# A change to a kernel

A Trainium2 kernel in raw Bass. Each change is traced through the code before it is run; then its result is given, and at the end why.

## The inputs

From the reference program:

~~~python
D_MODEL = 1024
BATCH = 1
SEQ = 256
DEPTH = 4
GRID_W = 64
CTX_LEN = 256
N_MIXERS = 3
N_CONV_LAYERS = (DEPTH + 2) // 3
N_SSM_LAYERS = (DEPTH + 1) // 3
N_ATTN_LAYERS = DEPTH // 3
DEEPNORM_ALPHA = (2 * DEPTH) ** 0.25
DEEPNORM_BETA = (8 * DEPTH) ** -0.25
LN_EPS = 1e-5
RMS_EPS = 1e-6
CONV_WIDTH = 31
SSM_D_INNER = 2 * D_MODEL
SSM_HEAD_DIM = 64
SSM_HEADS = SSM_D_INNER // SSM_HEAD_DIM
SSM_GROUPS = 8
SSM_HPG = SSM_HEADS // SSM_GROUPS
SSM_STATE = 128
SSM_CONV_WIDTH = 5
SSM_CHUNK = 128
SSM_BC = SSM_GROUPS * SSM_STATE
SSM_XBC = SSM_D_INNER + 2 * SSM_BC
SSM_IN = SSM_D_INNER + SSM_XBC + 2 * SSM_HEADS
ATTN_HEAD_DIM = 64
ATTN_HEADS = D_MODEL // ATTN_HEAD_DIM
ATTN_KV_HEADS = 4
ATTN_Q_PER_KV = ATTN_HEADS // ATTN_KV_HEADS
ATTN_QKV = (ATTN_HEADS + 2 * ATTN_KV_HEADS) * ATTN_HEAD_DIM
ATTN_BLOCK = 128
ROPE_THETA = 10000.0
FFN_HIDDEN = -(-8 * D_MODEL // (3 * 256)) * 256
F32 = jnp.float32
kernel_name = "hybrid_conv_ssd_gqa_diffusion_trunk"
~~~

The reference program's inputs, by name, type and shape:

~~~text
x: float32 [1, 256, 1024]
c: float32 [1, 1024]
ctx: float32 [1, 256, 1024]
c_ctx: float32 [1024]
ada_w: float32 [4, 1024, 6144]
ada_b: float32 [4, 6144]
ln_mix_g: float32 [4, 1024]
ln_mix_b: float32 [4, 1024]
ln_ffn_g: float32 [4, 1024]
ln_ffn_b: float32 [4, 1024]
ffn_w1: float32 [4, 1024, 2816]
ffn_w3: float32 [4, 1024, 2816]
ffn_w2: float32 [4, 2816, 1024]
conv_pw1_w: float32 [2, 1024, 2048]
conv_pw1_b: float32 [2, 2048]
conv_dw_w: float32 [2, 31, 1024]
conv_dw_b: float32 [2, 1024]
conv_norm_g: float32 [2, 1024]
conv_norm_b: float32 [2, 1024]
conv_pw2_w: float32 [2, 1024, 1024]
conv_pw2_b: float32 [2, 1024]
ssm_in_w: float32 [1, 1024, 6208]
ssm_conv_w: float32 [1, 5, 4096]
ssm_conv_b: float32 [1, 4096]
ssm_a_log: float32 [1, 64]
ssm_dt_bias: float32 [1, 64]
ssm_d: float32 [1, 32]
ssm_norm_g: float32 [1, 2048]
ssm_out_w: float32 [1, 2048, 1024]
attn_qkv_w: float32 [1, 1024, 1536]
attn_q_norm: float32 [1, 64]
attn_k_norm: float32 [1, 64]
attn_out_w: float32 [1, 1024, 1024]
~~~

## The kernel

This version passes the check below. Parts that the changes do not touch are left out, as marked.

~~~python
from contextlib import ExitStack
import numpy as np
import concourse.bass as bass
from concourse import mybir
F32 = mybir.dt.float32
F32R = mybir.dt.float32r
ALU = mybir.AluOpType
ACT = mybir.ActivationFunctionType
P = 128
D = 1024
KT = D // P
SEG = 256
N = 2 * SEG
DEPTH = 4
MIX, FFN = 0, 1
ALPHA = (2 * DEPTH) ** 0.25
# ... lines 17 to 21 left out
HT = FH // P
FG = HT // 2
DI = 2 * D
GROUPS = 8
HPG = 4
HD = 64
CW = 5
XW = SEG + CW - 1
CH = 128
NC = N // CH
PE_TAPS = {0: 9, 3: 11}
CONV_LAYERS, SSM_LAYER, ATTN_LAYER = (0, 3), 1, 2
# ... lines 34 to 37 left out
FFN_UNITS = 4 * FG + 2 * FG
def mix_base(L):
    return sum(MIXER_UNITS[i] + FFN_UNITS for i in range(L))
def ffn_base(L):
    return mix_base(L) + MIXER_UNITS[L]
UNITS = ffn_base(DEPTH - 1) + FFN_UNITS
NORMS = [("conv", 0), (MIX, 0), (FFN, 0), (MIX, 1), (FFN, 1), (MIX, 2), (FFN, 2), ("conv", 3), (MIX, 3), (FFN, 3)]
OPERANDS = [((MIX, 0), 8), (("conv", 0), 8), ((FFN, 0), 8), ((MIX, 1), 8), (("ssm", 1), 16), ((FFN, 1), 8), ((MIX, 2), 8),
            (("attn", 2), 8), ((FFN, 2), 8), ((MIX, 3), 8), (("conv", 3), 8), ((FFN, 3), 8)]
X_BASE = {key: sum(n for _, n in OPERANDS[:i]) for i, (key, _) in enumerate(OPERANDS)}
# ... lines 48 to 59 left out
PAR, NPAR = params()
CST = {"ident": 0, "mask_f": 128, "mask_b": 256, "rot": 384, "headmean": 512, "cos": 640, "sin": 896, "sel": 1152}
NCST = 1154
def program(nc, xT, condT, par_d, cst_d, adaw, wstream, out_d, layers=DEPTH):
    root = ExitStack()
    with root:
        def sb(name, shape, dt=F32, scope=root):
            return scope.enter_context(nc.sbuf_tensor(name, shape, dt))
        def sem(name):
            return root.enter_context(nc.semaphore(name))
        h = sb("h", [P, KT, N])
        xh = sb("xh", [P, KT, N], F32R)
        xl = sb("xl", [P, KT, N], F32R)
# ... lines 73 to 76 left out
        cst = sb("cst_sb", [P, NCST])
        condraw = sb("condraw", [P, KT, 2])
# ... lines 79 to 85 stand in the diff
        adarow = rs
        credit = sb("credit", [P, 4])
        bank = [root.enter_context(nc.psum_tensor(f"bank{i}", [P, N], F32)) for i in range(8)]
# ... lines 89 to 92 left out
        with ExitStack() as s:
# ... lines 94 to 97 left out
            cacc = sb("cacc", [P, 2, N], F32, s)
            cz = sb("cz", [P, KT * N], F32, s)
# ... lines 100 to 134 left out
        h_landed = sem("h_landed")
# ... lines 136 to 142 left out
        cond_ready = sem("cond_ready")
        x_ready = sem("x_ready")
# ... lines 145 to 156 stand in the diff
        pair_done = {L: sem(f"pair_done{L}") for L in range(layers)}
        gate_done = {L: sem(f"gate_done{L}") for L in range(layers)}
        hid_ready = {L: sem(f"hid_ready{L}") for L in range(layers)}
        cpair_free = {L: sem(f"cpair_free{L}") for L in CONV_LAYERS}
        diag_ready = {L: sem(f"diag_ready{L}") for L in CONV_LAYERS}
        taps_done = {L: sem(f"taps_done{L}") for L in CONV_LAYERS}
        cpair_done = {L: sem(f"cpair_done{L}") for L in CONV_LAYERS}
        cgate_done = {L: sem(f"cgate_done{L}") for L in CONV_LAYERS}
# ... lines 165 to 218 left out
        def segs(L):
            return (0, 1) if L < ATTN_LAYER else (1,)
        def first(L):
            return segs(L)[0] * SEG
        def tok(L):
            return slice(first(L), N)
        WIDE = ffn_base(ATTN_LAYER)
        def ring(n):
            return 2 if n < WIDE else 4
# ... lines 228 to 233 left out
        def col(name, k, width=1):
            at = PAR[name][0]
            return par[:, at + k:at + k + width]
        def modc(L, m, k, c):
            at = (m * KT + k) * 2 + c
            return mod[:, L % 2, at:at + 1]
        def half(a):
            return a.rearrange("p (s t) -> p s t", s=2)
        def lname(which):
            return ("mix", "ffn")[which]
# ... lines 244 to 246 left out
        def _(sp):
            sp.dma_start(par[:, :], par_d).then_inc(par_landed, 16)
            sp.dma_start(condraw[:, :, :], condT).then_inc(par_landed, 16)
            sp.dma_start(cst[:, :], cst_d).then_inc(par_landed, 16)
            sp.dma_start(h[:, :, :], xT).then_inc(h_landed, 16)
            def load(n, slot, split=None):
                if split is not None:
                    sp.wait_ge(split_ready, split)
                sp.dma_start(raw[:, slot, :], wstream[n, :, :]).then_inc(raw_landed[slot], 16)
# ... lines 256 to 258 left out
            with sp.Fori(1, whole // 4) as i:
                for slot in range(4):
                    load(i * 4 + slot, slot, i * 4 + (slot - 3))
# ... lines 262 to 268 stand in the diff
                    sp.dma_start(out_d[:, k, :], h[:, k, :]).then_inc(out_landed, 16)
            sp.wait_ge(out_landed, 16 * KT)
        @block.gpsimd
        def _(pool):
            pool.memset(credit[:, 0:1], 0.0).then_inc(split_free, 2)
            def low_part(base, g=0):
                hi, lo = split_slot(base)
                pool.wait_ge(hi_ready, g * 4 + base + 1)
                pool.tensor_tensor(lo, raw[:, base % 4, :], hi.bitcast(F32), ALU.subtract).then_inc(split_ready, 1)
# ... lines 278 to 286 left out
        def _(act):
# ... lines 288 to 291 left out
            def ada_row_out(c, b):
                act.wait_ge(ada_used, c * 2 + 2)
                act.activation(adarow[:, :], bank[b][:, :], ACT.Copy).then_inc(ada_row, 1)
            def high_part(base, g=0, stride=4):
                hi, _ = split_slot(base)
# ... lines 297 to 300 left out
                act.activation(hi, raw[:, base % 4, :], ACT.Copy).then_inc(hi_ready, 1)
            def high_parts(a, b):
                b = min(b, used)
                for a, b in ((a, min(b, WIDE)), (max(a, WIDE), b)):
                    if b - a >= 8:
                        with act.Fori(0, (b - a) // 4) as i:
                            for c in range(4):
                                high_part(a + c, i)
# ... lines 309 to 344 stand in the diff
                with act.Fori(0, 4) as g:
                    for c in range(3):
                        high_part(mix_base(L) + ring(mix_base(L)) + c, g)
                    for p in range(2):
# ... lines 349 to 353 left out
                        act.activation(act_tmp[:, p, tok(L)], bank[2 * p + 1][:, tok(L)], ACT.Sigmoid,
                                       bias=par[:, bass.ds(g * 2 + (PAR[f"pw1_b{j}"][0] + KT + p), 1)]
                                       ).then_inc(cgate_done[L], 1)
                    high_part(mix_base(L) + ring(mix_base(L)) + 3, g)
                    for p in range(2):
                        act.wait_ge(cpair_free[L], g * 2 + p + 3)
                        for i in range(PE_TAPS[L]):
                            w = par[:, bass.ds(g * (2 * (TAPS + 1)) + (p * (TAPS + 1) + PAR[f"dw{j}"][0] + i), 1)]
                            ins = act.activation(diag[:, p, i, :], cst[:, 0:P], ACT.Copy, scale=w)
                        ins.then_inc(diag_ready[L], 1)
                    if L == 0:
                        for i in range(2):
                            ada_row_out(g * 2 + (EARLY + i), 6)
# ... lines 367 to 384 stand in the diff
                if L + 1 < layers:
                    c0 = CHUNKS * (L + 1)
                    if L > 0:
                        act.wait_ge(x_ready, X_BASE[FFN, L] + 1)
                        load_ada(c0, 0, None)
                        load_ada(c0, 1, None)
                with act.Fori(0, FG) as g:
# ... lines 392 to 396 left out
                    high_part(ffn_base(L) + lead + 2, g)
                    for p in range(2):
                        if p == 0:
                            act.wait_ge(pair_done[L], g + 1)
                        else:
                            act.wait_ge(split_free, unit_done(ffn_base(L) + g * 4 + 3))
                        act.wait_ge(pair_free[L], g * 2 + p + 1)
# ... lines 404 to 410 stand in the diff
                if role < 2:
                    act.activation(zs[:, role, :], bank[role][:, :], ACT.Silu).then_inc(proj_read, 1)
                else:
                    r = role - 2
                    act.activation(xraw[:, r, :, 2:2 + SEG], half(bank[r % 2][:, :]), ACT.Copy).then_inc(proj_read, 1)
            def ssm_silu(g, par, r):
                act.wait_ge(conv_done, g * 4 + r + 1)
                act.activation(xc[:, par, r, :], tmp[:, r % 2, :], ACT.Silu).then_inc(xc_ready, 1)
            def ssm_group(it, gg):
                g = it * 2 + gg
                last = isinstance(it, int) and gg == 1
# ... lines 422 to 452 left out
            def ssm_mixer():
# ... lines 454 to 484 left out
                for g in range(GROUPS):
# ... lines 486 to 493 left out
                    act.activation(rs[:, :], bank[4 + g % 2][:, :], ACT.Ln, scale=4.0, bias=col("eps_rms", 0))
                    act.drain()
# ... lines 496 to 502 stand in the diff
                act.activation(credit[:, 3:4], col("one", 0), ACT.Copy).then_inc(qkv_free, 4)
                def copy_out(g, i, to):
                    for c in range(3):
                        high_part(b + 2 + c, g)
                    for t in range(4):
# ... lines 508 to 511 left out
                        dst, src = to(i, t)
                        act.activation(dst, src, ACT.Copy).then_inc(qkv_free, 1)
# ... lines 514 to 517 left out
                def head_scales(c0, src):
# ... lines 519 to 524 left out
                    for e in range(2):
                        act.activation(rsh[:, e, :], rsh[:, e, :], ACT.Exp, scale=-0.5).then_inc(hrs_ready, 1)
# ... lines 527 to 530 left out
                def numerators(t, s):
                    act.wait_ge(mx_ready, t + 1)
                    act.activation(prob[:, s % 4, :], bank[s % 4][:, :], ACT.Exp, scale=0.125,
                                   bias=asm_[:, s % 4, 1:2], accum_out=asm_[:, s % 4, 2:3]).then_inc(ex_ready, 1)
                def steps(it, last):
                    for s in range(8):
                        if not (last and s == 7):
                            numerators(it * 8 + s + 1, s + 1)
                        act.wait_ge(ptr_done, it * 8 + s + 1)
                        act.activation(pT[:, s % 2, :], bank[4 + s % 2][:, :], ACT.Copy).then_inc(pt_ready, 1)
                numerators(0, 0)
# ... lines 542 to 548 stand in the diff
                load_ada(0, slot, None)
            act.activation(cond[:, :, 0:2], condraw[:, :, :], ACT.Silu).then_inc(cond_ready, 1)
            with act.Fori(0, EARLY) as c:
                load_ada(c + 1, 0, c * 2 + 1)
# ... lines 553 to 572 stand in the diff
                whi, wlo = split_slot(like)
                pe.wait_ge(split_ready, n + 1)
                for t in range(4):
                    if before is not None:
                        before(t)
                    for kk in range(2):
                        w = slice((kk * 4 + t) * P, (kk * 4 + t + 1) * P)
                        hi, lo = xk[kk]
                        for i, (a, b) in enumerate(((whi, hi), (wlo, hi), (whi, lo))):
                            mm = pe.matmul(banks[t][:, cols], a[:, w], b, start=start and kk == 0 and i == 0,
                                           stop=last and kk == 1 and i == 2)
                    if t == 3:
                        mm.then_inc(split_free, 1)
                    elif last and tile_done and tile_done[t] is not None:
                        mm.then_inc(tile_done[t], 1)
            def x_tiles(cols, ku):
                return [(xh[:, 2 * ku + kk, cols], xl[:, 2 * ku + kk, cols]) for kk in range(2)]
            def out_product(n0, L, operand):
# ... lines 591 to 608 stand in the diff
                    pe.wait_ge(ada_landed[s], 16 * (c + 1))
                    for k in range(4):
                        mm = pe.matmul(bank[b][32 * k:32 * k + 32, :], cond[:, 4 * s + k, :], ada[:, s, k, :],
                                       start=s == 0, stop=s == 1)
                    mm.then_inc(ada_used, 1)
            def ada_columns(c, b=5, at=0):
                pe.wait_ge(ada_row, c + 1)
                for q in range(4):
                    mm = pe.matmul(bank[b][:, bass.ds(at + 2 * q, 2)], adarow[:, q * P:(q + 1) * P],
                                   cst[:, CST["sel"]:CST["sel"] + 2], start=True, stop=True)
                mm.then_inc(ada_col, 1)
            def conv_mixer(L):
# ... lines 621 to 629 left out
                def taps(g):
                    for p in range(2):
                        pe.wait_ge(diag_ready[L], g * 2 + p + 1)
                        for i in range(PE_TAPS[L]):
                            mm = pe.matmul(half(bank[4 + p][:, :])[:, segs(L)[0]:2, :], diag[:, p, i, :],
                                           vbuf[:, p, segs(L)[0]:2, i:i + SEG], start=i == 0, stop=i == PE_TAPS[L] - 1)
                        mm.then_inc(taps_done[L], 1)
# ... lines 637 to 646 left out
                with pe.Fori(0, 3) as g:
                    project(g + 1, lambda ku: late_modulation(g, ku))
# ... lines 649 to 658 stand in the diff
                    if t % 2 == 0:
                        pe.wait_ge(pair_free[L], g * 2 + t // 2 + 1)
                with pe.Fori(0, FG) as g:
                    for ku in range(4):
                        pe.wait_ge(x_ready, X_BASE[FFN, L] + 2 * ku + 2)
                        four_tiles(g * 4 + (ffn_base(L) + ku), ffn_base(L) + ku, x_tiles(tok(L), ku), bank[0:4], tok(L),
# ... lines 665 to 672 left out
                n0 = ffn_base(L) + 4 * FG
# ... lines 674 to 677 left out
                for s in range(2):
                    if s == 1 and L + 1 < layers:
                        pe.wait_ge(mod_ready, CHUNKS * (L + 2))
                    banks = bank[4 * s:4 * s + 4]
                    def unit(ku, j, start, last):
                        four_tiles(n0 + FG * s + ku, n0 + FG * s + j, [hid(ku * 2), hid(ku * 2 + 1)], banks, tok(L),
# ... lines 684 to 696 stand in the diff
                for k in range(KT):
                    w = slice(k * P, (k + 1) * P)
                    for i, (a, b) in enumerate(((wh, xh), (wl, xh), (wh, xl))):
                        mm = pe.matmul(to[:, :], a[:, slot, w], b[:, k, :], start=k == 0 and i == 0,
                                       stop=k == KT - 1 and i == 2)
                mm.then_inc(split_free, 1)
            ORDER = ((0, 1, 2, 3), (1, 0, 3, 2))
            def ssm_group(it, gg):
                g = it * 2 + gg
                last = isinstance(it, int) and gg == 1
                B, C, x0 = xc[:, gg, 0, :], xc[:, gg, 1, :], xc[:, gg, 2:4, :]
# ... lines 708 to 782 left out
            def ssm_mixer():
# ... lines 784 to 805 left out
                n0 = mix_base(SSM_LAYER) + 49
                def x16(k):
                    a, b = (xh, xl) if k < KT else (x2h, x2l)
                    return a[:, k % KT, :], b[:, k % KT, :]
                def group_square(g):
                    pe.wait_ge(gsq_ready, 2 * g + 2)
# ... lines 812 to 828 stand in the diff
                def group(g, cols):
                    def before(t):
                        pe.wait_ge(qkv_free, g * 4 + t + 1)
                    for ku in range(4):
                        pe.wait_ge(x_ready, X_BASE[MIX, L] + 2 * ku + 2)
# ... lines 834 to 839 left out
                for c in range(NC):
                    for t in range(2):
                        at = (c % 2) * 2 * P + t * P
                        mm = pe.transpose(bank[6 + c // 2][:, at:at + P], kv[:, t, c * CH:(c + 1) * CH], cst[:, 0:P])
# ... lines 844 to 865 left out
                def steps(it, last):
                    for s in range(9):
# ... lines 868 to 878 left out
                        if s:
# ... lines 880 to 884 left out
                            for c in range(NC):
                                mm = pe.matmul(bank[6 + a][64 * e:64 * e + 64, qt * CH:(qt + 1) * CH], vtok[:, c, v],
# ... lines 887 to 899 left out
            for L in range(layers):
                if L in CONV_LAYERS:
                    conv_mixer(L)
                elif L == SSM_LAYER:
# ... lines 904 to 912 stand in the diff
                dve.wait_ge(ada_used, c * 2 + 2)
                dve.tensor_copy(adarow[:, :], bank[4][:, :]).then_inc(ada_row, 1)
            def ada_to_mod(c, chunk, L):
                dve.wait_ge(ada_col, c + 1)
                dve.tensor_tensor(mod[:, L % 2, bass.ds(chunk * 8, 8)], bank[5][:, 0:8],
                                  par[:, bass.ds(chunk * 8 + (PAR["ada_b"][0] + 96 * L), 8)], ALU.add
                                  ).then_inc(mod_ready, 1)
            def finish_mod(L, scales=(1, 4)):
                dve.drain()
                for m in scales:
                    s = mod[:, L % 2, m * 16:m * 16 + 16]
                    dve.tensor_scalar(s, s, 1.0, None, ALU.add)
                if L in CONV_LAYERS and 4 in scales:
                    gate = mod[:, L % 2, 32:48].rearrange("p (k c) -> p k c", c=2)
                    b = col(f"pw2_b{CONV_LAYERS.index(L)}", 0, KT)
# ... lines 928 to 951 stand in the diff
                    else:
                        dve.wait_ge(split_free, unit_done(n_sweep[s]))
                    for c in segs(L):
# ... lines 955 to 990 stand in the diff
                        dve.wait_ge(taps_done[L], m + 1)
                        dve.scalar_tensor_tensor(
                            vbuf[:, p, lo:2, PAD:PAD + SEG], half(bank[2 * p][:, :])[:, lo:2, :],
                            par[:, bass.ds(m + PAR[f"pw1_b{j}"][0], 1)], half(act_tmp[:, p, :])[:, lo:2, :],
                            ALU.add, ALU.mult).then_inc(cpair_free[L], 1)
                        dve.tensor_copy(dwc[:, p, :],
                                        par[:, bass.ds(m * (TAPS + 1) + PAR[f"dw{j}"][0], TAPS + 1)])
                    dve.drain()
                    for tap in range(PE_TAPS[L], TAPS):
                        for p in range(2):
                            acc = half(cacc[:, p, :])[:, lo:2, :]
                            v = vbuf[:, p, lo:2, tap:tap + SEG]
                            w = dwc[:, p, tap:tap + 1]
                            if tap == PE_TAPS[L]:
                                dve.tensor_scalar(acc, v, w, dwc[:, p, TAPS:TAPS + 1], ALU.mult, ALU.add)
# ... lines 1006 to 1026 stand in the diff
                    dve.drain()
                    dve.tensor_tensor(xl[:, m, tok(L)], z(m), xh[:, m, tok(L)].bitcast(F32), ALU.subtract
                                      ).then_inc(x_ready, 1)
            def ffn(L):
                dve.memset(credit[:, 2:3], 0.0).then_inc(pair_free[L], 2)
                with dve.Fori(0, FG) as g:
# ... lines 1033 to 1072 left out
            ORDER = ((0, 1, 2, 3), (1, 0, 3, 2))
# ... lines 1074 to 1077 left out
                def wide(a, n):
                    shape = list(a.shape)
                    return a.unsqueeze(len(shape)).broadcast_to(shape + [n])
# ... lines 1081 to 1241 left out
            def attn_mixer():
# ... lines 1243 to 1306 left out
                probabilities(0, 0)
                with dve.Fori(0, 3) as it:
# ... lines 1309 to 1323 stand in the diff
                    sweeps = [mix_base(L) + 19, mix_base(L) + 23]
                elif L == SSM_LAYER:
                    ssm_mixer()
                    sweeps = [mix_base(L) + 56, mix_base(L) + 64]
# ... lines 1328 to 1339 stand in the diff
        w = np.concatenate([w, np.zeros((w.shape[0], P - w.shape[1] % P), w.dtype)], axis=1)
    return w.reshape(w.shape[0] // P, P, w.shape[1] // P, P).transpose(0, 2, 1, 3)
# ... lines 1342 to 1344 left out
def weight_units(i, layers=DEPTH):
# ... lines 1346 to 1354 left out
    def sweeps(t, kn):
# ... lines 1356 to 1358 left out
    for L in range(layers):
        if L in CONV_LAYERS:
# ... lines 1361 to 1397 left out
    for L in range(DEPTH):
# ... lines 1399 to 1409 left out
    conv = np.concatenate([np.asarray(i["ssm_conv_w"][0]), np.asarray(i["ssm_conv_b"])])
# ... lines 1411 to 1439 left out
def laid_out(i, layers=DEPTH):
# ... lines 1441 to 1461 left out
~~~

## The check

Each version is built for the chip and then run in the instruction-level simulator with its race detector on. The run must end, and the outputs must be finite and agree with the reference within bounds. A version can fail by a data race, a semaphore race, a deadlock, NaN or inf, wrong values, a read of memory that it has not written, or a refusal by the build. The simulator fills memory that was never written with NaN and refuses most reads of bytes that still belong to an earlier tile.

## Change 1, to the kernel above

~~~diff
--- before.py
+++ after.py
@@ -79,7 +79,8 @@
         cond = sb("cond", [P, KT, 32])
         mod = sb("mod", [P, 2, 96])
         gbias = sb("gbias", [P, KT, 2])
-        meanm = sb("meanm", [P, P])
+        meanm = sb("meanm", [P, 2, P])
+        affine = sb("affine", [P, 56])
         tmp = sb("tmp", [P, 2, N])
         act_tmp = sb("act_tmp", [P, 2, N])
         rs = sb("rs", [P, N])
@@ -145,12 +146,15 @@
         ah_ready = sem("ah_ready")
         y_done = sem("y_done")
         z_ready = sem("z_ready")
-        mean_done = sem("mean_done")
-        zc_ready = sem("zc_ready")
+        shift_done = sem("shift_done")
+        d_ready = sem("d_ready")
         sq_ready = sem("sq_ready")
         sq_used = sem("sq_used")
+        delta_done = sem("delta_done")
+        var_ready = sem("var_ready")
         rstd_ready = sem("rstd_ready")
-        n_ready = sem("n_ready")
+        u_ready = sem("u_ready")
+        xf_ready = sem("xf_ready")
         h_ready = sem("h_ready")
         silu_ready = sem("silu_ready")
         pair_free = {L: sem(f"pair_free{L}") for L in range(layers)}
@@ -262,7 +266,7 @@
             for n in range(whole, used):
                 load(n, n % 4, n - 3)
             for k in range(KT):
-                sp.wait_ge(h_ready, KT * (2 * layers - 1) + k + 1)
+                sp.wait_ge(h_ready, k + 1)
                 if layers == DEPTH:
                     sp.dma_start(out_d[:, k, :], h[:, k, SEG:N]).then_inc(out_landed, 16)
                 else:
@@ -309,36 +313,60 @@
                         a += (b - a) // 4 * 4
                     for n in range(a, b):
                         high_part(n)
-            def residual(L, which):
-                biased = which == MIX and L in CONV_LAYERS
+            def first_residual():
                 for k in range(KT):
-                    act.wait_ge(x_ready, X_BASE[which, L] + k + 1)
-                    for c in segs(L):
+                    act.wait_ge(x_ready, k + 1)
+                    for c in range(2):
                         t = slice(c * SEG, (c + 1) * SEG)
-                        if biased:
-                            ins = act.activation(h[:, k, t], h[:, k, t], ACT.Identity, scale=ALPHA,
-                                                 bias=gbias[:, k, c:c + 1])
-                        else:
-                            ins = act.activation(h[:, k, t], h[:, k, t], ACT.Copy, scale=ALPHA)
+                        ins = act.activation(h[:, k, t], h[:, k, t], ACT.Identity, scale=ALPHA, bias=gbias[:, k, c:c + 1])
                     ins.then_inc(ah_ready, 1)
-            def norm_scale(kind, L, src):
+            def squares(kind, L, src, tiles):
                 li = NORMS.index((kind, L))
-                act.preload_act_table_set("natural_log_exp_and_others")
-                for m in range(KT):
-                    act.wait_ge(zc_ready, KT * li + m + 1)
+                for m in tiles:
+                    act.wait_ge(d_ready, KT * li + m + 1)
                     if m >= 2:
                         act.wait_ge(sq_used, KT * li + m - 1)
                     act.activation(act_tmp[:, m % 2, tok(L)], src(m), ACT.Square).then_inc(sq_ready, 1)
-                act.wait_ge(sq_used, KT * li + KT)
-                act.activation(rs[:, tok(L)], bank[1][:, tok(L)], ACT.Ln, bias=col("eps_ln", 0))
+            def inverse_deviation(kind, L):
+                act.wait_ge(var_ready, NORMS.index((kind, L)) + 1)
+                act.activation(rs[:, tok(L)], tmp[:, 1, tok(L)], ACT.Ln, bias=col("eps_ln", 0))
                 act.drain()
                 act.activation(rs[:, tok(L)], rs[:, tok(L)], ACT.Exp, scale=-0.5).then_inc(rstd_ready, 1)
-            def norm_bias(kind, L):
-                li = NORMS.index((kind, L))
-                for m in range(KT):
-                    act.wait_ge(n_ready, KT * li + m + 1)
-                    act.activation(h[:, m, tok(L)], h[:, m, tok(L)], ACT.Identity,
-                                   bias=col(f"ln_{lname(kind)}_b{L}", m)).then_inc(h_ready, 1)
+            def post_norm(L, which, a, end):
+                li = NORMS.index((which, L))
+                src = lambda m: h[:, m, tok(L)]
+                act.preload_act_table_set("natural_log_exp_and_others")
+                early = end if end <= WIDE else end + 2
+                high_parts(a, early)
+                squares(which, L, src, range(4))
+                high_parts(early, early + 1)
+                squares(which, L, src, range(4, KT))
+                inverse_deviation(which, L)
+                final = which == FFN and L == layers - 1
+                def next_residual(k):
+                    act.wait_ge(x_ready, x0 + k + 1)
+                    act.activation(h[:, k, tok(L)], h[:, k, tok(L)], ACT.Identity, scale=affine[:, 32 + k:33 + k],
+                                   bias=affine[:, 40 + k:41 + k]).then_inc(ah_ready, 1)
+                if final:
+                    for k in range(KT):
+                        act.wait_ge(u_ready, KT * li + k + 1)
+                        act.activation(src(k), src(k), ACT.Identity, scale=col(f"ln_ffn_g{L}", k),
+                                       bias=col(f"ln_ffn_b{L}", k)).then_inc(h_ready, 1)
+                    return
+                x0 = X_BASE[(FFN, L) if which == MIX else (MIX, L + 1)]
+                for k in range(KT):
+                    act.wait_ge(u_ready, KT * li + k + 1)
+                    for c in segs(L):
+                        t = slice(c * SEG, (c + 1) * SEG)
+                        ins = act.activation(act_tmp[:, k % 2, t], h[:, k, t], ACT.Identity,
+                                             scale=affine[:, 2 * k + c:2 * k + c + 1],
+                                             bias=affine[:, 16 + 2 * k + c:17 + 2 * k + c])
+                    ins.then_inc(xf_ready, 1)
+                    if k >= 1:
+                        next_residual(k - 1)
+                    if k == 2:
+                        high_parts(early + 1, end + ring(end))
+                next_residual(KT - 1)
             def conv_mixer(L):
                 j = CONV_LAYERS.index(L)
                 act.preload_act_table_set("sigmoid_and_others")
@@ -367,18 +395,23 @@
                             load_ada(g * 2 + (EARLY + i + 1), 0, g * 4 + (2 * (EARLY + i) + 1))
                             load_ada(g * 2 + (EARLY + i + 1), 1, g * 4 + (2 * (EARLY + i) + 2))
                 n = N - first(L)
-                norm_scale("conv", L, lambda m: cz[:, m * n:(m + 1) * n])
+                li = NORMS.index(("conv", L))
+                act.preload_act_table_set("natural_log_exp_and_others")
+                squares("conv", L, lambda m: cz[:, m * n:(m + 1) * n], range(KT))
+                inverse_deviation("conv", L)
                 act.preload_act_table_set("silu_and_others")
                 for m in range(KT):
-                    act.wait_ge(n_ready, KT * NORMS.index(("conv", L)) + m + 1)
+                    act.wait_ge(u_ready, KT * li + m + 1)
                     z = cz[:, m * n:(m + 1) * n]
-                    act.activation(z, z, ACT.Silu, bias=col(f"cn_b{j}", m)).then_inc(silu_ready, 1)
+                    act.activation(z, z, ACT.Silu, scale=col(f"cn_g{j}", m), bias=col(f"cn_b{j}", m)
+                                   ).then_inc(silu_ready, 1)
                 lead = mix_base(L) + 16 + ring(mix_base(L))
-                high_parts(lead, lead + 2)
                 if L == 0:
+                    high_parts(lead, lead + 2)
                     act.wait_ge(mod_done, 1)
-                residual(L, MIX)
-                high_parts(lead + 2, ffn_base(L) + ring(ffn_base(L)))
+                    first_residual()
+                    lead += 2
+                post_norm(L, MIX, lead, ffn_base(L))
             def ffn(L):
                 act.preload_act_table_set("silu_and_others")
                 lead = ring(ffn_base(L))
@@ -404,7 +437,7 @@
                         act.activation(act_tmp[:, p, tok(L)], bank[2 * p][:, tok(L)], ACT.Silu
                                        ).then_inc(gate_done[L], 1)
                     high_part(ffn_base(L) + lead + 3, g)
-                high_parts(ffn_base(L) + 4 * FG + lead, ffn_base(L) + FFN_UNITS + lead)
+                post_norm(L, FFN, ffn_base(L) + 4 * FG + lead, ffn_base(L) + FFN_UNITS)
             def ssm_project(q, role):
                 n = mix_base(SSM_LAYER) + q
                 act.wait_ge(split_free, unit_done(n))
@@ -496,7 +529,7 @@
                     act.activation(rs[:, :], rs[:, :], ACT.Exp, scale=-0.5).then_inc(grs_ready, 1)
                     if g:
                         high_part(b + 50 + g)
-                high_parts(b + 58, b + 67)
+                post_norm(SSM_LAYER, MIX, b + 58, b + 65)
             def attn_mixer():
                 b = mix_base(ATTN_LAYER)
                 act.preload_act_table_set("natural_log_exp_and_others")
@@ -542,7 +575,7 @@
                 with act.Fori(0, 3) as it:
                     steps(it, False)
                 steps(3, True)
-                high_parts(b + 14, ffn_base(ATTN_LAYER) + ring(ffn_base(ATTN_LAYER)))
+                post_norm(ATTN_LAYER, MIX, b + 14, WIDE)
             act.wait_ge(par_landed, 48)
             act.wait_ge(cleared, 1)
             for slot in range(2):
@@ -553,20 +586,13 @@
                 load_ada(c + 1, 1, c * 2 + 2)
             high_parts(0, 2)
             for L in range(layers):
-                if L not in CONV_LAYERS:
-                    residual(L, MIX)
                 if L in CONV_LAYERS:
                     conv_mixer(L)
                 elif L == SSM_LAYER:
                     ssm_mixer()
                 else:
                     attn_mixer()
-                norm_scale(MIX, L, lambda m: h[:, m, tok(L)])
-                norm_bias(MIX, L)
-                residual(L, FFN)
                 ffn(L)
-                norm_scale(FFN, L, lambda m: h[:, m, tok(L)])
-                norm_bias(FFN, L)
         @block.tensor
         def _(pe):
             def four_tiles(n, like, xk, banks, cols, start, last=False, tile_done=(), before=None):
@@ -591,18 +617,31 @@
                 for s in range(2):
                     for ku in range(4):
                         n = n0 + 4 * s + ku
+                        if s == 1 and ku == 3:
+                            moments(MIX, L, h_tiles(L), range(4))
                         pe.wait_ge(x_ready, X_BASE[operand, L] + (KT if operand == "attn" else 2 * ku + 2))
                         four_tiles(n, n, x_tiles(tok(L), ku), bank[4 * s:4 * s + 4], tok(L), ku == 0, ku == 3,
                                    [y_done] * 3)
-            def norm_sums(kind, L, src):
+                        if s == 1 and ku == 0:
+                            shift(MIX, L, h_tiles(L))
+                moments(MIX, L, h_tiles(L), range(4, KT))
+            def h_tiles(L):
+                return lambda m: h[:, m, tok(L)]
+            def shift(kind, L, src):
                 li = NORMS.index((kind, L))
-                for m in range(KT):
-                    pe.wait_ge(z_ready, KT * li + m + 1)
-                    mm = pe.matmul(bank[0][:, tok(L)], meanm[:, :], src(m), start=m == 0, stop=m == KT - 1)
-                mm.then_inc(mean_done, 1)
-                for m in range(KT):
+                for m in range(4):
+                    pe.wait_ge(z_ready, 4 * li + m + 1)
+                    mm = pe.matmul(bank[0][:, tok(L)], meanm[:, 1, :], src(m), start=m == 0, stop=m == 3)
+                mm.then_inc(shift_done, 1)
+            def moments(kind, L, src, tiles):
+                li = NORMS.index((kind, L))
+                for m in tiles:
+                    pe.wait_ge(d_ready, KT * li + m + 1)
+                    mm = pe.matmul(bank[1][:, tok(L)], meanm[:, 0, :], src(m), start=m == 0, stop=m == KT - 1)
+                    if m == KT - 1:
+                        mm.then_inc(delta_done, 1)
                     pe.wait_ge(sq_ready, KT * li + m + 1)
-                    pe.matmul(bank[1][:, tok(L)], meanm[:, :], act_tmp[:, m % 2, tok(L)], start=m == 0,
+                    pe.matmul(bank[2][:, tok(L)], meanm[:, 0, :], act_tmp[:, m % 2, tok(L)], start=m == 0,
                               stop=m == KT - 1).then_inc(sq_used, 1)
             def ada_rows(c, b=4):
                 for s in range(2):
@@ -649,10 +688,12 @@
                     taps(g)
                 for ku in range(3):
                     late_modulation(3, ku)
-                taps(3)
                 pe.wait_ge(cpair_free[L], 2 + KT)
                 n = N - first(L)
-                norm_sums("conv", L, lambda m: cz[:, m * n:(m + 1) * n])
+                z = lambda m: cz[:, m * n:(m + 1) * n]
+                shift("conv", L, z)
+                taps(3)
+                moments("conv", L, z, range(KT))
                 out_product(mix_base(L) + 16, L, "conv")
             def ffn(L):
                 def before(t):
@@ -684,13 +725,18 @@
                                    start, last, [y_done] * 3)
                     pe.wait_ge(hid_ready[L], HT - 2)
                     unit(0, 0, True, False)
+                    if s == 1:
+                        shift(FFN, L, h_tiles(L))
                     with pe.Fori(0, (FG - 3) // 4) as i:
                         for j in range(1, 5):
                             unit(i * 4 + j, j, False, False)
                     for j in range(1 + (FG - 3) // 4 * 4, FG - 1):
                         unit(j, j, False, False)
+                    if s == 1:
+                        moments(FFN, L, h_tiles(L), range(4))
                     pe.wait_ge(hid_ready[L], HT)
                     unit(FG - 1, FG - 1, False, True)
+                moments(FFN, L, h_tiles(L), range(4, KT))
             def one_tile(q, slot, to):
                 n = q + mix_base(SSM_LAYER)
                 pe.wait_ge(split_ready, n + 1)
@@ -812,17 +858,22 @@
                     if g >= 2:
                         pe.wait_ge(grs_ready, g - 1)
                     for e in range(2):
-                        mm = pe.matmul(bank[4 + g % 2][:, :], meanm[:, :], act_tmp[:, e, :], start=e == 0, stop=e == 1)
+                        mm = pe.matmul(bank[4 + g % 2][:, :], meanm[:, 0, :], act_tmp[:, e, :], start=e == 0, stop=e == 1)
                     mm.then_inc(gsq_used, 1)
                 group_square(0)
                 for s in range(2):
                     for ku in range(8):
                         if s == 0 and ku + 1 < GROUPS:
                             group_square(ku + 1)
+                        if s == 1 and ku == 7:
+                            moments(MIX, SSM_LAYER, h_tiles(SSM_LAYER), range(4))
                         pe.wait_ge(x_ready, X_BASE["ssm", SSM_LAYER] + 2 * ku + 2)
                         n = n0 + 8 * s + ku
                         four_tiles(n, n, [x16(2 * ku), x16(2 * ku + 1)], bank[4 * s:4 * s + 4], tok(SSM_LAYER), ku == 0,
                                    ku == 7, [y_done] * 3)
+                        if s == 1 and ku == 0:
+                            shift(MIX, SSM_LAYER, h_tiles(SSM_LAYER))
+                moments(MIX, SSM_LAYER, h_tiles(SSM_LAYER), range(4, KT))
             def attn_mixer():
                 L = ATTN_LAYER
                 b = mix_base(L)
@@ -904,9 +955,7 @@
                     ssm_mixer()
                 else:
                     attn_mixer()
-                norm_sums(MIX, L, lambda m: h[:, m, tok(L)])
                 ffn(L)
-                norm_sums(FFN, L, lambda m: h[:, m, tok(L)])
         @block.vector
         def _(dve):
             def ada_to_sbuf(c):
@@ -928,24 +977,54 @@
                     for c in range(2):
                         dve.tensor_tensor(gbias[:, :, c], gate[:, :, c], b, ALU.mult)
                 dve.drain()
-            def modulate(L, which, k):
-                if (which, L) == (MIX, 0):
-                    dve.wait_ge(h_landed, 16)
-                else:
-                    dve.wait_ge(h_ready, KT * (2 * L + which - 1) + k + 1)
-                both = (which, L) == (MIX, ATTN_LAYER)
-                for c in (0, 1) if both else segs(L):
+            def first_operand(k):
+                for c in range(2):
                     t = slice(c * SEG, (c + 1) * SEG)
-                    sc, sh = modc(L, 3 * which + 1, k, c), modc(L, 3 * which, k, c)
+                    sc, sh = modc(0, 1, k, c), modc(0, 0, k, c)
                     dve.tensor_scalar(xh[:, k, t], h[:, k, t], sc, sh, ALU.mult, ALU.add)
                     dve.tensor_scalar(tmp[:, k % 2, t], h[:, k, t], sc, sh, ALU.mult, ALU.add)
                 dve.drain()
-                t = slice(0, N) if both else tok(L)
-                dve.tensor_tensor(xl[:, k, t], tmp[:, k % 2, t], xh[:, k, t].bitcast(F32), ALU.subtract
+                dve.tensor_tensor(xl[:, k, :], tmp[:, k % 2, :], xh[:, k, :].bitcast(F32), ALU.subtract
                                   ).then_inc(x_ready, 1)
-            def residual_sum(L, which, n_sweep):
+            def fold_affine(L, which):
+                nl, m = (L, 3) if which == MIX else (L + 1, 0)
+                g, b = (col(f"ln_{lname(which)}_{x}{L}", 0, KT) for x in "gb")
+                two = lambda a: a.rearrange("p (k c) -> p k c", c=2)
+                wide = lambda a: a.unsqueeze(2).broadcast_to([P, KT, 2])
+                sc, sh = (two(mod[:, nl % 2, i * 16:i * 16 + 16]) for i in (m + 1, m))
+                dve.tensor_tensor(two(affine[:, 0:16]), sc, wide(g), ALU.mult)
+                dve.tensor_tensor(two(affine[:, 16:32]), sc, wide(b), ALU.mult)
+                dve.tensor_scalar(affine[:, 32:40], g, ALPHA, None, ALU.mult)
+                dve.tensor_scalar(affine[:, 40:48], b, ALPHA, None, ALU.mult)
+                dve.drain()
+                dve.tensor_tensor(two(affine[:, 16:32]), two(affine[:, 16:32]), sh, ALU.add)
+                if which == FFN and nl in CONV_LAYERS:
+                    dve.tensor_tensor(affine[:, 40:48], affine[:, 40:48], gbias[:, :, 1], ALU.add)
+            def deviations(kind, L, src):
+                li = NORMS.index((kind, L))
+                t = tok(L)
+                dve.wait_ge(delta_done, li + 1)
+                dve.tensor_copy(tmp[:, 0, t], bank[1][:, t])
+                dve.drain()
+                dve.tensor_tensor(tmp[:, 1, t], tmp[:, 0, t], tmp[:, 0, t], ALU.mult)
+                dve.drain()
+                dve.wait_ge(sq_used, KT * li + KT)
+                dve.tensor_tensor(tmp[:, 1, t], bank[2][:, t], tmp[:, 1, t], ALU.subtract).then_inc(var_ready, 1)
+                for m in range(3):
+                    centre(src(m), L)
+            def centre(z, L):
+                dve.tensor_tensor(z, z, tmp[:, 0, tok(L)], ALU.subtract)
+            def normalise(kind, L, m, src):
+                li = NORMS.index((kind, L))
+                if m == 0:
+                    dve.wait_ge(rstd_ready, li + 1)
+                dve.tensor_tensor(src(m), src(m), rs[:, tok(L)], ALU.mult).then_inc(u_ready, 1)
+            def post_norm(L, which, n_sweep):
+                li = NORMS.index((which, L))
+                src = lambda m: h[:, m, tok(L)]
+                final = which == FFN and L == layers - 1
                 dve.wait_ge(ah_ready, KT * (2 * L + which) + KT)
-                for m in range(KT):
+                def residual_sum(m, done):
                     s, t = divmod(m, 4)
                     if t < 3:
                         dve.wait_ge(y_done, 6 * (2 * L + which) + 3 * s + t + 1)
@@ -955,36 +1034,52 @@
                         u = slice(c * SEG, (c + 1) * SEG)
                         ins = dve.scalar_tensor_tensor(h[:, m, u], bank[m][:, u], modc(L, 3 * which + 2, m, c),
                                                        h[:, m, u], ALU.mult, ALU.add)
-                    ins.then_inc(z_ready, 1)
-            def centre(kind, L, src):
-                li = NORMS.index((kind, L))
-                dve.wait_ge(mean_done, li + 1)
-                for m in range(KT):
-                    dve.tensor_tensor(src(m), src(m), bank[0][:, tok(L)], ALU.subtract).then_inc(zc_ready, 1)
-            def scaled(kind, L, m, z, gain):
-                li = NORMS.index((kind, L))
-                if m == 0:
-                    dve.wait_ge(rstd_ready, li + 1)
-                dve.scalar_tensor_tensor(z, z, gain, rs[:, tok(L)], ALU.mult, ALU.mult).then_inc(n_ready, 1)
-            def post_norm(L, which, then=None):
-                src = lambda m: h[:, m, tok(L)]
-                centre(which, L, src)
-                for m in range(KT):
-                    scaled(which, L, m, src(m), col(f"ln_{lname(which)}_g{L}", m))
-                    if then is not None and m >= 2:
-                        modulate(*then, m - 2)
-                if then is not None:
-                    modulate(*then, KT - 2)
-                    modulate(*then, KT - 1)
+                    ins.then_inc(done, 1)
+                for m in range(4):
+                    residual_sum(m, z_ready)
+                if not final:
+                    fold_affine(L, which)
+                dve.wait_ge(shift_done, li + 1)
+                for m in range(4):
+                    dve.tensor_tensor(src(m), src(m), bank[0][:, tok(L)], ALU.subtract).then_inc(d_ready, 1)
+                for m in range(4, KT):
+                    dve.tensor_tensor(src(m), src(m), bank[0][:, tok(L)], ALU.subtract)
+                dve.drain()
+                for m in range(4, KT):
+                    residual_sum(m, d_ready)
+                deviations(which, L, src)
+                x0 = None if final else X_BASE[(FFN, L) if which == MIX else (MIX, L + 1)]
+                def low(k):
+                    dve.wait_ge(xf_ready, xf_before + k + 1)
+                    dve.tensor_tensor(xl[:, k, tok(L)], act_tmp[:, k % 2, tok(L)], xh[:, k, tok(L)].bitcast(F32),
+                                      ALU.subtract).then_inc(x_ready, 1)
+                xf_before = KT * (2 * L + which)
+                for k in range(KT):
+                    normalise(which, L, k, src)
+                    dve.drain()
+                    if not final:
+                        for c in segs(L):
+                            t = slice(c * SEG, (c + 1) * SEG)
+                            dve.tensor_scalar(xh[:, k, t], h[:, k, t], affine[:, 2 * k + c:2 * k + c + 1],
+                                              affine[:, 16 + 2 * k + c:17 + 2 * k + c], ALU.mult, ALU.add)
+                    if k + 3 < KT:
+                        centre(src(k + 3), L)
+                    if k and not final:
+                        low(k - 1)
+                if not final:
+                    dve.drain()
+                    low(KT - 1)
             def conv_mixer(L):
                 j = CONV_LAYERS.index(L)
+                li = NORMS.index(("conv", L))
                 lo = segs(L)[0]
                 dve.memset(vbuf[:, :, :, 0:PAD], 0.0)
                 dve.memset(vbuf[:, :, :, PAD + SEG:VW], 0.0)
                 dve.memset(credit[:, 2:3], 0.0).then_inc(cpair_free[L], 2)
                 dve.memset(credit[:, 3:4], 0.0).then_inc(taps_done[L], 2)
                 n = N - first(L)
-                with dve.Fori(0, 4) as g:
+                z = lambda m: cz[:, m * n:(m + 1) * n]
+                def pair(g, last, counted):
                     for p in range(2):
                         m = g * 2 + p
                         dve.wait_ge(cgate_done[L], m + 1)
@@ -1006,21 +1101,39 @@
                             else:
                                 dve.scalar_tensor_tensor(acc, v, w, acc, ALU.mult, ALU.add)
                         dve.drain()
+                        if last and tap == PE_TAPS[L] + 4:
+                            dve.wait_ge(shift_done, li + 1)
+                            for m in range(KT - 2):
+                                dve.tensor_tensor(z(m), z(m), bank[0][:, tok(L)], ALU.subtract).then_inc(d_ready, 1)
+                    if last:
+                        for p in range(2):
+                            acc = cacc[:, p, tok(L)]
+                            dve.tensor_tensor(acc, acc, bank[0][:, tok(L)], ALU.subtract)
+                        dve.drain()
                     for p in range(2):
                         m = g * 2 + p
                         dve.wait_ge(taps_done[L], m + 3)
-                        dve.tensor_tensor(cz[:, bass.ds(m * n, n)], cacc[:, p, tok(L)], bank[4 + p][:, tok(L)], ALU.add
-                                          ).then_inc(z_ready, 1)
+                        ins = dve.tensor_tensor(cz[:, bass.ds(m * n, n)], cacc[:, p, tok(L)], bank[4 + p][:, tok(L)],
+                                                ALU.add)
+                        if last:
+                            ins.then_inc(d_ready, 1)
+                        elif counted:
+                            ins.then_inc(z_ready, 1)
+                with dve.Fori(0, 2) as g:
+                    pair(g, False, True)
+                pair(2, False, False)
+                pair(3, True, False)
+                deviations("conv", L, z)
                 if L == 0:
                     dve.wait_ge(ada_col, CHUNKS)
                     dve.tensor_tensor(mod[:, 0, 8 * EARLY:96], bank[7][:, 0:96 - 8 * EARLY],
                                       col("ada_b", 8 * EARLY, 96 - 8 * EARLY), ALU.add).then_inc(mod_ready, CHUNKS - EARLY)
                     finish_mod(0, (4,))
                     dve.memset(credit[:, 2:3], 0.0).then_inc(mod_done, 1)
-                z = lambda m: cz[:, m * n:(m + 1) * n]
-                centre("conv", L, z)
                 for m in range(KT):
-                    scaled("conv", L, m, z(m), col(f"cn_g{j}", m))
+                    normalise("conv", L, m, z)
+                    if m + 3 < KT:
+                        centre(z(m + 3), L)
                 for m in range(KT):
                     dve.wait_ge(silu_ready, KT * j + m + 1)
                     dve.tensor_copy(xh[:, m, tok(L)], z(m))
@@ -1309,15 +1422,17 @@
                     steps(it, False)
                 steps(3, True)
             dve.memset(cond[:, :, :], 0.0).then_inc(cleared, 1)
-            dve.memset(meanm[:, :], 1.0 / D)
+            dve.memset(meanm[:, 0, :], 1.0 / D)
+            dve.memset(meanm[:, 1, :], 2.0 / D)
             dve.drain()
             dve.wait_ge(par_landed, 48)
             with dve.Fori(0, EARLY) as c:
                 ada_to_sbuf(c)
                 ada_to_mod(c, c, 0)
             finish_mod(0, (1,))
+            dve.wait_ge(h_landed, 16)
             for k in range(KT):
-                modulate(0, MIX, k)
+                first_operand(k)
             for L in range(layers):
                 if L in CONV_LAYERS:
                     conv_mixer(L)
@@ -1328,12 +1443,10 @@
                 else:
                     attn_mixer()
                     sweeps = [mix_base(L) + 15, mix_base(L) + 19]
-                residual_sum(L, MIX, sweeps)
-                post_norm(L, MIX, (L, FFN))
+                post_norm(L, MIX, sweeps)
                 ffn(L)
                 n0 = ffn_base(L) + 4 * FG
-                residual_sum(L, FFN, [n0 + FG - 1, n0 + 2 * FG - 1])
-                post_norm(L, FFN, (L + 1, MIX) if L + 1 < layers else None)
+                post_norm(L, FFN, [n0 + FG - 1, n0 + 2 * FG - 1])
 def tiles(w):
     w = np.asarray(w)
     if w.shape[1] % P:
~~~

### Trace

1. The hunks in order.
   - Buffers: `meanm` becomes [P, 2, P], and `affine` [P, 56] is new (+736 B per partition).
   - Semaphores: `shift_done`, `d_ready`, `delta_done`, `var_ready`, `u_ready` and `xf_ready` replace `mean_done`, `zc_ready` and `n_ready`.
   - SP: output waits become `k + 1` on `h_ready`.
   - ACT: `first_residual`, `squares`, `inverse_deviation` and `post_norm` replace the old residual, scale and bias steps; the conv, ffn, ssm and attn tails call `post_norm`.
   - PE: `shift` (bank 0) and `moments` (banks 1 and 2) are threaded into the output sweeps; `taps(3)` moves after the conv shift; `meanm[:, 0, :]` is used in SSM.
   - DVE: `first_operand`, `fold_affine`, `deviations`, `centre`, `normalise`, a new `post_norm`, and conv `pair` unrolled for g = 2 and 3.
   - Setup: two memsets of `meanm`, and one `h_landed` wait.

2. Arithmetic. `meanm[:, 1, :]` holds 2/1024, summed over four tiles of 128 rows, so bank 0 is the mean of the first 512 channels. d = z - shift, bank 1 is mean d, bank 2 is mean d², and the variance is bank 2 - delta². Then u = (d - delta)·rstd. The gain and bias are applied in `affine`, in the conv Silu, or in the final Identity. `affine[:, 0:16]` is sc·g, 16:32 is sc·b + sh, 32:40 is ALPHA·g and 40:48 is ALPHA·b, plus `gbias` at c = 1 for layer 3. Layer 3 handles segment 1 only. The values agree with the old form.

3. Counts. `z_ready` gains 4 per norm. Conv gets them from `Fori(0, 2)` times two pairs; `post_norm` gets them from m = 0..3. `shift` waits for 4·li + 1..4. `d_ready` gains 8: conv has six in the tap loop and two on the last sums; `post_norm` has four and four. `ah_ready` gains 8 from `first_residual` and 8 from each non-final `post_norm`, matching `KT * (2 * L + which) + KT`. `h_ready` is now raised only by the final norm, so SP's waits for 1..8 fit.

4. Can conv pair 3 deadlock? DVE waits for `shift_done` inside the taps. PE needs `cpair_free` at 10, which pair 3 raises before its taps, and `z_ready` from pairs 0 and 1. `shift` then runs before `taps(3)`. Bank 0 was read by the vbuf operation that raised `cpair_free`. No cycle. The loop variable `m` is recomputed after the shift loop, so indices 6 and 7 are right.

5. Can ACT and PE lock in an output sweep? For L = 0, end = 24 and ring = 2. ACT splits units 20..23; unit 23 needs 21 freed, which PE reaches without moments. PE's shift after unit 20 needs only z tiles 0..3, from the first sweep. Moments 0..3 precede unit 23, already split. ACT then takes unit 24, which needs 22 freed before those moments. With ring 4, `early = end + 2`: unit end + 1 needs end - 3, and end + 2 needs end - 2; both were passed. At WIDE, `early` stays at end, and the first four squares release PE's last unit. The slot waits in lines 297–300 are left out, but the order leaves room.

6. PSUM. In `post_norm`, `shift` overwrites bank 0 only after `z_ready` shows that DVE read it. Moments write banks 1 and 2 after `d_ready`, later on DVE than the residual reads. DVE copies bank 1 after `delta_done` while PE may still write bank 2, a different bank. Bank 2 is read after the last `sq_used`. The Trainium skill's PSUM page places collisions on bank × quadrant, so this holds.

7. `act_tmp` ping-pong. `xf` at k writes `act_tmp[:, k % 2]`, last read by `low(k - 2)`. ACT passed `x_ready` for k - 2 inside `next_residual(k - 2)`, one trip earlier. DVE's `low(k - 1)` needs `xf` k - 1, available before ACT blocks. At k = 0 the square buffers are spent, as `sq_used` was waited for. Closed.

8. `affine` ownership. `fold_affine` rewrites it after the `ah_ready` wait, which covers the last ACT use of the previous contents. Its writes are followed by drains before DVE reads and before `u_ready`. Closed.

9. DVE read after write. In `post_norm`, the subtraction over tiles 4..7 is followed by `dve.drain()` before `residual_sum(4)`, although three operations stand between. `normalise(k)` is followed by a drain before the `xh` write, and a drain stands before `low(KT - 1)`. Now `deviations`: the variance operation raises `var_ready`, then `centre(src(m), L)` runs for m = 0, 1, 2 with no increment. What orders centre(0), which writes h tile 0, before normalise(0), which reads and rewrites it? The only wait is `rstd_ready`, whose chain starts at `var_ready`, before the centres. No drain intervenes. Removed with the old code was `zc_ready` on each centre, which led through the squares to `rstd_ready`.

10. The conv loop. For L = 0, `finish_mod` drains after centres 0..2, so those close. The loop then issues normalise 0, centre 3, normalise 1, centre 4, normalise 2, centre 5, normalise 3, with no drain. Centre 3 writes z(3) in `cz`, and normalise 3 reads it. `rstd_ready` is waited for only at m = 0, and `u_ready` is not awaited by DVE. Nothing explicit orders the pair.

11. Does queue order close it? The Trainium skill's VectorE page says that the per-operation DRAIN does not make a same-engine read after write safe, though one intervening operation removed the measured staleness. Values may therefore come out right on silicon. A detector judging by drains and semaphores sees an unordered pair. The tap loop's drain after each two-operation tap fits that stricter accounting, since there one operation already stands between dependents.

12. Weighing. Values, counts, slots and banks close. The exposed places are centre 3 to normalise 3 in the first conv norm, and centre 0 to normalise 0 in `post_norm`. The first would be met in layer 0 as a data race between two accesses of `cz`. The remaining uncertainty is whether the detector accepts in-order Vector operations with others between. The forecast is a data race.

Verdict before the run: it fails with a data race (chance of passing: 40 in 100).

### Result

The version failed with a data race.

~~~text
RaceCondition: Single-core race (core 0)
READ(cz) without proper synchronization with prior op WRITE(cz) which is DVE instruction #277, but this READ is only synchronized with DVE instructions through #274.
Prior Instruction I-9821 : DVE TensorTensor out=[dt.float32@cz_set+1536:[[4096, 128], [1, 512]]] in=[dt.float32@cz_set+1536:[[4096, 128], [1, 512]], dt.float32@tmp_set:[[1024, 128], [1, 512]]] op=AluOpType.subtract 
Current Instruction I-9826 : DVE TensorTensor out=[dt.float32@cz_set+1536:[[4096, 128], [1, 512]]] in=[dt.float32@cz_set+1536:[[4096, 128], [1, 512]], dt.float32@rs_set:[[512, 128], [1, 512]]] op=AluOpType.mult  update:S[u_ready]++1
~~~

## Trying a fix

Steps 9 and 10 found this. The message's write #277, `cz` at +1536, is centre 3; the read, I-9826 with `u_ready`, is normalise 3, synchronized only through #274. Drains must separate the pairs in the conv loop and after the first three centres in `deviations`.

~~~diff
--- before.py
+++ after.py
@@ -1013,4 +1013,5 @@
                 for m in range(3):
                     centre(src(m), L)
+                dve.drain()
             def centre(z, L):
                 dve.tensor_tensor(z, z, tmp[:, 0, tok(L)], ALU.subtract)
@@ -1133,4 +1134,5 @@
                 for m in range(KT):
                     normalise("conv", L, m, z)
+                    dve.drain()
                     if m + 3 < KT:
                         centre(z(m + 3), L)
~~~

The drain in `deviations` orders centres 0 to 2 before their normalises in every norm. In the conv loop at least two drains lie between centre m + 3 and normalise m + 3, the last tile included. In `post_norm` the printed drain after each normalise covers later tiles. No semaphore count or buffer changes. The remaining risk is a second fault in later layers, such as a slot wait in left-out lines, which this early race hid. Chance of passing: 84 in 100.

The patched version passed the check.

With the drains at both places the check finds no race and no second fault; the patched version was not run on a chip. The patch cures the fault. It adds more order than needed: it puts eight drains in the conv loop, while two, one after centre 5 and one after centre 7, would cover centres 3 to 7. The two hunks were not run apart, so the need for the drain in `deviations` rests on the printed code, not on a message.

## Why change 1 failed

The rule, from the message: a DVE read needs synchronization with the earlier DVE write, and queue order does not count. Before the change, `zc_ready`, the squares and `rstd_ready` led from each centring to the scaling.

On a chip, likely only the checker objects: the VectorE page says one intervening DVE operation removed the measured stale reads, and four stand here. It still refuses the DRAIN as a general guarantee.

The trace in hindsight. Step 10 decided it, and the message settles step 11's doubt: the checker rejects the pair even with four DVE operations between. Step 9's second place is a real unordered pair in the failing code; the patched version closes it with the drain in `deviations`. Step 5 rested partly on slot waits that are left out, and the pass shows no deadlock in the simulator. Step 12's list of exposed places is too short: in the conv loop centres 4 to 7 are as unordered with their normalises as centre 3 is, and layer 3's conv norm, which has no `finish_mod` drain, leaves centres 0 to 2 open as well.

To carry over. When a change drops a per-tile semaphore from an in-place DVE operation, look for a drain or a semaphore chain from each such write to the next DVE operation on that tile, even if other DVE operations stand between.
